# A change to a kernel

A Trainium2 kernel in Tile. Each change is traced through the code before it is run; then its result is given, and at the end why.

## The inputs

From the reference program:

~~~python
D_MODEL = 2048
BATCH = 1
SEQ = 256
DEPTH = 1
GROUP_WIDTH = D_MODEL // 4
GDN_HEAD_DIM = 128
GDN_HEADS = GROUP_WIDTH // GDN_HEAD_DIM
HGRN_HEAD_DIM = 128
HGRN_HEADS = GROUP_WIDTH // HGRN_HEAD_DIM
S5_CH = 16
S5_GROUPS = GROUP_WIDTH // S5_CH
S5_STATE = 64
LRU_BLOCKS = 8
LRU_BLOCK_DIM = GROUP_WIDTH // LRU_BLOCKS
LRU_C = 8.0
CONV_WIDTH = 4
CHUNK = 64
D_FF = ((8 * D_MODEL // 3 + 255) // 256) * 256
PLE_DIM = 256
DN_ALPHA = (2 * DEPTH) ** 0.25
DN_BETA = (8 * DEPTH) ** -0.25
LN_EPS = 1e-5
RMS_EPS = 1e-6
IN_SPLIT = (3 * GROUP_WIDTH, GROUP_WIDTH, GDN_HEADS, GDN_HEADS,
            GROUP_WIDTH, GROUP_WIDTH, GROUP_WIDTH, GROUP_WIDTH,
            GROUP_WIDTH,
            GROUP_WIDTH, GROUP_WIDTH)
IN_COLS = sum(IN_SPLIT)
kernel_name = 'hybrid_parallel_heads_gdn_hgrn2_s5_rglru'
~~~

The reference program's inputs, by name, type and shape:

~~~text
x: float32 [1, 256, 2048]
p: float32 [1, 1, 256, 256]
ln_g: float32 [1, 4, 2048]
ln_b: float32 [1, 4, 2048]
ffn_wi: float32 [1, 2, 2048, 11264]
ffn_wo: float32 [1, 2, 5632, 2048]
mix_w_in: float32 [1, 2048, 5640]
mix_w_out: float32 [1, 2048, 2048]
gdn_conv_w: float32 [1, 4, 1536]
gdn_A_log: float32 [1, 4]
gdn_dt_bias: float32 [1, 4]
gdn_norm_g: float32 [1, 128]
hgrn_lb_logits: float32 [1, 512]
hgrn_norm_g: float32 [1, 128]
s5_lam_re: float32 [1, 32, 64]
s5_lam_im: float32 [1, 32, 64]
s5_log_dt: float32 [1, 32]
s5_B_re: float32 [1, 32, 64, 16]
s5_B_im: float32 [1, 32, 64, 16]
s5_C_re: float32 [1, 32, 16, 64]
s5_C_im: float32 [1, 32, 16, 64]
s5_D: float32 [1, 512]
s5_glu_w: float32 [1, 512, 512]
s5_glu_b: float32 [1, 512]
lru_conv_w: float32 [1, 4, 512]
lru_conv_b: float32 [1, 512]
lru_wa: float32 [1, 8, 64, 64]
lru_ba: float32 [1, 512]
lru_wx: float32 [1, 8, 64, 64]
lru_bx: float32 [1, 512]
lru_param: float32 [1, 512]
branch_norm_g: float32 [1, 2, 512]
ple_w: float32 [1, 256, 2048]
ple_gate_w: float32 [1, 2048, 2048]
~~~

## The kernel

This version passes the check below. Parts that the changes do not touch are left out, as marked.

~~~python
import math
from contextlib import ExitStack
import concourse.bass as bass
import concourse.tile as tile
from concourse import mybir
from concourse._compat import with_exitstack
F32 = mybir.dt.float32
F32R = mybir.dt.float32r
AF = mybir.ActivationFunctionType
ALU = mybir.AluOpType
PSUM = bass.MemoryType.PSUM
D = 2048
KD = 16
DFF = 5632
NJ = 11
KF = 44
ALPHA = 2.0 ** 0.25
LN_EPS = 1e-5
RMS_EPS = 1e-6
NSLOT = 43
class Build:
    def __init__(self, ctx, tc, a, out):
        self.ctx, self.tc, self.nc, self.a, self.out = ctx, tc, tc.nc, a, out
        self.S = ctx.enter_context(tc.tile_pool(name="S", bufs=NSLOT))
        self.P = ctx.enter_context(tc.tile_pool(name="P", bufs=8, space=PSUM))
        self.C = ctx.enter_context(tc.tile_pool(name="C", bufs=1))
        self.W = ctx.enter_context(tc.tile_pool(name="W", bufs=2))
        self.uid = 0
        self.bg = []
# ... lines 30 to 35 left out
        self.flags = set()
        self.cnt = {}
    def nm(self, s):
        self.uid += 1
        return f"{s}{self.uid}"
    def slot(self, shape, dt=F32, name="s"):
        n = 1
        for d in shape:
            n *= d
        t = self.S.tile([128, 1024], dt, tag="s", name=self.nm(name))
        v = t[:, :n]
        if len(shape) == 2:
            v = v.rearrange("p (a b) -> p a b", a=shape[0])
        elif len(shape) == 3:
            v = v.rearrange("p (a b c) -> p a b c", a=shape[0], b=shape[1])
        return v
    def bank(self, shape=(512,), name="ps"):
        t = self.P.tile([128, 512], F32, tag="p", name=self.nm(name))
        n = 1
        for d in shape:
            n *= d
        v = t[:, :n]
        if len(shape) == 2:
            v = v.rearrange("p (a b) -> p a b", a=shape[0])
        return v
    def work(self, n, tag, dt=F32, bufs=None):
        return self.W.tile([128, n], dt, tag=tag, name=self.nm(tag), bufs=bufs)
    def t2(self, a=0):
        t = self.W.tile([128, 512], F32, tag="t2", name=self.nm("t2"), bufs=8)
        return t.rearrange("p (a b) -> p a b", a=a) if a else t
    def wait(self, *keys):
        while not all(k in self.flags for k in keys):
            yield
    def y_done(self, key):
        self.cnt[key] = self.cnt.get(key, 0) + 1
    def tick(self, n=1):
        for _ in range(n):
            for g in list(self.bg):
                try:
                    next(g)
                except StopIteration:
                    self.bg.remove(g)
    def drain(self):
        while self.bg:
            self.tick()
    def budget(self, split, raw):
        self.n_split, self.n_raw = split, raw
    def load_w(self, n):
        for _ in range(n):
            src = self.wq[self.pd]
            t = self.slot((1024,), F32, "wr")
            dst = t.rearrange("p (a b) -> p a b", a=2) if len(src.shape) == 3 else t
            self.nc.sync.dma_start(out=dst, in_=src)
            self.raw[self.pd] = t
            self.pd += 1
# ... lines 91 to 106 left out
    def get(self):
        i = self.pg
        self.pg += 1
        self.pump()
        return self.hilo.pop(i)
    def mm3(self, ps, xhi, xlo, whi, wlo, first, last):
        mm = self.nc.tensor.matmul
        mm(ps, lhsT=xhi, rhs=whi, start=first, stop=False)
        mm(ps, lhsT=xhi, rhs=wlo, start=False, stop=False)
        mm(ps, lhsT=xlo, rhs=whi, start=False, stop=last)
    def setup(self):
        nc, C = self.nc, self.C
        self.ident = C.tile([128, 128], F32, name="ident")
        nc.sync.dma_start(out=self.ident, in_=self.a["cst"][:, 0:128])
        self.nhalf = C.tile([128, 1], F32, name="nhalf")
        nc.vector.memset(self.nhalf, -0.5)
        warm = C.tile([128, 1], F32, name="warm")
        self.act(warm, self.nhalf, AF.Silu)
    def load_gb(self, i):
        g = [self.slot((1024,), F32, "g") for _ in range(2)]
        b = [self.slot((1024,), F32, "b") for _ in range(2)]
        for h in range(2):
            for t, s in ((g[h], self.a["ln_g"]), (b[h], self.a["ln_b"])):
                self.nc.scalar.dma_start(out=t, in_=s[0, i:i + 1, h * 1024:(h + 1) * 1024].partition_broadcast(128))
        return g, b
    def xpart(self, T, n):
        return self.x[T][n // 2][:, (n % 2) * 512:(n % 2) * 512 + 512]
    def evac(self, T, n, ps, st):
        nc = self.nc
        xs = self.xpart(T, n)
        nc.vector.scalar_tensor_tensor(out=xs, in0=xs, scalar=ALPHA, in1=ps, op0=ALU.mult, op1=ALU.add)
        nc.vector.bn_stats(out=st[:, n * 6:n * 6 + 6], in_=xs)
    def ln_gen(self, T, st, gb, last=False):
        nc = self.nc
        mv = self.work(2, "mv")
        nc.vector.bn_aggr(out=mv, in_=st)
        rs = self.work(2, "rs")
        nc.vector.tensor_scalar(out=rs[:, 0:1], in0=mv[:, 1:2], scalar1=LN_EPS, scalar2=None, op0=ALU.add)
        nc.gpsimd.tensor_tensor(out=rs[:, 1:2], in0=rs[:, 0:1], in1=self.nhalf, op=ALU.pow)
        g, b = gb
        def apply(n):
            xs = self.xpart(T, n)
            sl = slice((n % 2) * 512, (n % 2) * 512 + 512)
            nc.vector.scalar_tensor_tensor(out=xs, in0=xs, scalar=mv[:, 0:1], in1=g[n // 2][:, sl], op0=ALU.subtract, op1=ALU.mult)
            nc.vector.scalar_tensor_tensor(out=xs, in0=xs, scalar=rs[:, 1:2], in1=b[n // 2][:, sl], op0=ALU.mult, op1=ALU.add)
            if last:
                nc.sync.dma_start(out=self.out[0, T * 128:(T + 1) * 128, n * 512:(n + 1) * 512], in_=xs)
        if last:
            for n in range(4):
                apply(n)
            return
        apply(0)
        apply(1)
        yield
        if T:
            yield
        for n in range(4):
            self.xt_piece(T, n)
            if n < 2:
                apply(n + 2)
            yield
    def new_xt(self):
        self.xh = [self.slot((4, 256), F32R, "xh") for _ in range(4)]
        self.xl = [self.slot((4, 256), F32R, "xl") for _ in range(4)]
    def xt_piece(self, T, n):
        nc = self.nc
        xs = self.xpart(T, n)
        ps = self.bank((4, 128), "xtp")
        for c in range(4):
            nc.tensor.transpose(ps[:, c], xs[:, c * 128:(c + 1) * 128], self.ident)
        hi = self.xh[n][:, :, T * 128:(T + 1) * 128]
        nc.scalar.copy(out=hi, in_=ps)
        nc.vector.tensor_tensor(out=self.xl[n][:, :, T * 128:(T + 1) * 128], in0=ps, in1=hi.bitcast(F32), op=ALU.subtract)
    def xT(self, T, k):
        s = slice(T * 128, (T + 1) * 128)
        return self.xh[k // 4][:, k % 4, s], self.xl[k // 4][:, k % 4, s]
    def hT(self, T, k):
        s = slice(T * 128, (T + 1) * 128)
        return self.hh[k // 4][:, k % 4, s], self.hl[k // 4][:, k % 4, s]
    def q_ffn(self, i):
        wi = self.a["ffn_wi"][0, i].rearrange("k (g f) -> k g f", g=2)
        for j in range(NJ):
            for k in range(KD):
                self.wq.append(wi[k * 128:(k + 1) * 128, :, j * 512:(j + 1) * 512])
        self.q_down(self.a["ffn_wo"][0, i], KF, 4)
    def q_down(self, w, K, last):
        order = [(k, h) for k in range(K - last) for h in range(2)] + [(k, h) for h in range(2) for k in range(K - last, K)]
        for k, h in order:
            self.wq.append(w[k * 128:(k + 1) * 128, h * 1024:(h + 1) * 1024])
    def groups(self, n, first, last=()):
        rest = n - sum(first) - sum(last)
        return list(first) + [1] * rest + list(last)
    def ffn(self, i, lead):
        nc = self.nc
        self.hh, self.hl = [], []
        def h_gen(j, T, pg, pu):
            sil = self.t2()
            nc.scalar.activation(out=sil, in_=pg, func=AF.Silu)
            h = self.t2()
            nc.vector.scalar_tensor_tensor(out=h, in0=sil, scalar=0.5, in1=pu, op0=ALU.mult, op1=ALU.mult)
            yield
            yield
            ps = self.bank((4, 128), "hT")
            for c in range(4):
                nc.tensor.transpose(ps[:, c], h[:, c * 128:(c + 1) * 128], self.ident)
            s = slice(T * 128, (T + 1) * 128)
            hi = self.hh[j][:, :, s]
            nc.scalar.copy(out=hi, in_=ps)
            nc.vector.tensor_tensor(out=self.hl[j][:, :, s], in0=ps, in1=hi.bitcast(F32), op=ALU.subtract)
        for j in range(NJ):
            self.budget(*((4, 3) if j < 7 else (3, 3) if j < 10 else (2, 3)))
            if j == 1:
                self.pool_mod = 0
            gs = self.groups(KD, lead if j == 0 else ())
            ps = [None, None]
            k0 = 0
            for gi, gn in enumerate(gs):
                wt = []
                for T in range(2):
                    if k0 == 0:
                        ps[T] = [self.bank(), self.bank()]
                    for kk in range(gn):
                        if T == 0:
                            wt.append(self.get())
                        k = k0 + kk
                        xhi, xlo = self.xT(T, k)
                        whi, wlo = wt[kk]
                        for g in range(2):
                            s = slice(g * 512, g * 512 + 512)
                            self.mm3(ps[T][g], xhi, xlo, whi[:, s], wlo[:, s], k == 0, k == KD - 1)
                        self.tick()
                    if k0 + gn == KD:
                        if T == 0:
                            self.hh.append(self.slot((4, 256), F32R, "hh"))
                            self.hl.append(self.slot((4, 256), F32R, "hl"))
                        self.bg.append(h_gen(j, T, *ps[T]))
                k0 += gn
        self.down(KF, self.hT, [2], [4], i * 2)
    def down(self, K, lhs, first, last, li, final=False, evac=None):
        gs = self.groups(K, first, last)
        ps = [None, None]
        st = [self.work(24, "st") for _ in range(2)]
        k0 = 0
        gb = None
        for gi, gn in enumerate(gs):
            end = k0 + gn == K
            if gi == len(gs) - 10:
                gb = self.load_gb(li)
                self.budget(8, 3)
                if li == 0:
                    self.beta_dec()
            if gi == len(gs) - 6:
                self.pool_mod = 2
            if end:
                self.drain()
                self.pool_mod = 1
                self.budget(4, 3)
                if not final:
                    self.new_xt()
            wt = []
            for T in range(2):
                if k0 == 0:
                    if T:
                        self.drain() if K == KF else None
                    ps[T] = [self.bank() for _ in range(4)]
                if not end:
                    for kk in range(gn):
                        if T == 0:
# ... lines 275 to 295 left out
    def small(self, shape, name="m"):
        n = 1
        for d in shape:
            n *= d
        t = self.C.tile([128, n], F32, name=self.nm(name))
        if len(shape) == 2:
            t = t.rearrange("p (a b) -> p a b", a=shape[0])
        return t
    def tt(self, out, a, b, op, eng=None):
        (eng or self.nc.vector).tensor_tensor(out=out, in0=a, in1=b, op=op)
    def mul(self, out, a, b, eng=None):
        self.tt(out, a, b, ALU.mult, eng)
    def add(self, out, a, b, eng=None):
        self.tt(out, a, b, ALU.add, eng)
    def sub(self, out, a, b, eng=None):
        self.tt(out, a, b, ALU.subtract, eng)
    def ts(self, out, a, s1, s2, op0, op1):
        self.nc.vector.tensor_scalar(out=out, in0=a, scalar1=s1, scalar2=s2, op0=op0, op1=op1)
    def stt(self, out, a, s, b, op0, op1):
        self.nc.vector.scalar_tensor_tensor(out=out, in0=a, scalar=s, in1=b, op0=op0, op1=op1)
    def act(self, out, a, f, **kw):
        self.nc.scalar.activation(out=out, in_=a, func=f, **kw)
    def load_x(self):
        nc = self.nc
        self.x = [[self.slot((1024,), F32, "x") for _ in range(2)] for _ in range(2)]
        def ld(T, n):
            nc.sync.dma_start(out=self.xpart(T, n), in_=self.a["x"][0, T * 128:(T + 1) * 128, n * 512:(n + 1) * 512])
        for n in range(4):
            ld(0, n)
            self.load_w(1)
        for n in range(4):
            self.load_w(1)
            ld(1, n)
        self.new_xt()
        def gen():
            for n in range(4):
                self.xt_piece(1, n)
                yield
        for n in range(4):
            self.xt_piece(0, n)
        self.bg.append(gen())
    def load_params(self):
        nc, a = self.nc, self.a
        self.chp = self.small((96,), "chp")
        nc.gpsimd.dma_start(out=self.chp, in_=a["chp"])
        self.row = self.small((264,), "row")
        nc.gpsimd.dma_start(out=self.row, in_=a["row"].partition_broadcast(128))
        self.sI = self.C.tile([16, 8], F32, name="sI")
        nc.gpsimd.dma_start(out=self.sI, in_=a["cst"][0:16, 2240:2248])
        self.ones = self.small((128,), "ones")
        nc.vector.memset(self.ones, 1.0)
        self.eps_rms = self.small((1,), "epsr")
        nc.vector.memset(self.eps_rms, RMS_EPS)
    def ch(self, i):
        return self.chp[:, i:i + 4]
    def softplus(self, x, n):
        W = lambda: self.small((n,), "sp")
# ... lines 353 to 355 left out
        self.act(e, e, AF.Exp, scale=-1.0)
# ... lines 357 to 375 left out
    def prep_small(self):
        nc = self.nc
        lbl = self.ch(92)
        e, r, self.lb, self.oml = (self.small((4,), "lb") for _ in range(4))
        for _ in range(12):
            yield
        self.sub(e, lbl, lbl)
        yield
        self.act(e, e, AF.Exp)
        yield
        nc.vector.reciprocal(out=r, in_=e)
        yield
        self.mul(e, e, r)
        yield
        self.sub(self.lb, e, e)
        yield
        self.ts(self.oml, self.lb, -1.0, 1.0, ALU.mult, ALU.add)
        yield
        np_ = self.small((4,), "np")
        self.ts(np_, self.ch(76), -1.0, None, ALU.mult, ALU.bypass)
        sp = yield from self.softplus(np_, 4)
        self.la8 = self.small((4,), "la8")
        self.ts(self.la8, sp, -8.0, None, ALU.mult, ALU.bypass)
        self.p8 = self.small((4,), "p8")
        self.ts(self.p8, sp, 8.0, None, ALU.mult, ALU.bypass)
        yield
        self.eA = self.small((4,), "eA")
        self.act(self.eA, self.row[:, 0:4], AF.Exp)
        yield
    def s5_prep(self):
        nc, a = self.nc, self.a
        S = lambda *sh: self.small(sh, "s5")
# ... lines 408 to 413 left out
        for _ in range(12):
# ... lines 415 to 417 left out
        MAGIC = 12582912.0
# ... lines 419 to 425 left out
        def rnd(n, v):
            self.ts(n, v, I2PI, MAGIC, ALU.mult, ALU.add)
            yield
            self.ts(n, n, MAGIC, None, ALU.subtract, ALU.bypass)
            yield
# ... lines 431 to 444 left out
        yield
        def sincos(cs, sn, hs, m, n, ph):
            sh = [128, cs.shape[1], 16] if cs.shape[2] == 16 else [128, 16, cs.shape[2]]
            if cs.shape[2] == 16:
# ... lines 449 to 478 left out
        self.act(th, x, AF.Tanh, scale=0.5)
# ... lines 480 to 507 left out
        cs, sn, ph, n2 = (self.slot((16, 64), F32, "s5t") for _ in range(4))
# ... lines 509 to 517 left out
        BC = self.slot((1024,), F32, "bc")
# ... lines 519 to 521 left out
        for _ in range(8):
# ... lines 523 to 543 left out
        def table():
            t = self.slot((8, 128), F32, "s5T")
            nc.gpsimd.memset(t, 0.0)
            return t.rearrange("p g (j h d) -> p g j h d", j=4, h=2)
        def store(tab, j):
            def go(f):
                for h in range(2):
                    s = slice(64 * h, 64 * h + 64)
                    f(tab[s, :, j, h, :], s)
            return go
        flat = lambda t: t.rearrange("p g j h d -> p (g j h d)")
        mat = lambda t: t.rearrange("p g j h d -> p g (j h d)")
        for hf in range(2):
            q = slice(8 * hf, 8 * hf + 8)
            M = [table(), table()]
# ... lines 559 to 573 left out
            L = [table(), table()]
            Z = [table(), table()]
# ... lines 576 to 610 left out
    def s5_load(self, idx):
        t = [self.slot((1024,), F32, "s5l") for _ in idx]
        for v, i in zip(t, idx):
            self.nc.gpsimd.dma_start(out=v, in_=self.s5tab[i])
        return t
    def split_to(self, src, hi, lo):
        self.nc.scalar.copy(out=hi, in_=src)
        self.sub(lo, src, hi.bitcast(F32))
    def rms_cm(self, y, gcol, key):
        nc = self.nc
        sq = self.slot((4, 256), F32, "sq")
        self.act(sq, y, AF.Square)
        yield
        ps = self.bank((256,), "rms")
        for c in range(4):
            nc.tensor.matmul(ps, lhsT=self.ones, rhs=sq[:, c], start=c == 0, stop=c == 3)
        rt = self.slot((2, 256), F32, "rt")
        self.act(rt[:, 0], ps, AF.Sqrt, scale=1.0 / 512.0, bias=self.eps_rms)
        nc.vector.reciprocal(out=rt[:, 1], in_=rt[:, 0])
        yield
        g = self.ch(gcol)
        for c in range(4):
            self.stt(sq[:, c], y[:, c], g[:, c:c + 1], rt[:, 1], ALU.mult, ALU.mult)
        hi = self.slot((4, 256), F32R, "yh")
        lo = self.slot((4, 256), F32R, "yl")
        self.split_to(sq, hi, lo)
        self.y[key] = (hi, lo)
        self.y_done(key)
        yield
    def s5_pre(self):
        self.s5t = self.s5_load([0, 1, 2, 3, 10, 11, 12])
    def s5(self, ps):
# ... lines 643 to 645 left out
        U = self.slot((16, 64), F32, "U")
# ... lines 647 to 709 left out
        for i in range(2):
            nc.gpsimd.dma_start(out=gw[i], in_=self.a["s5_glu_w"][0, i * 256:(i + 1) * 256, :].rearrange("(a p) n -> p a n", p=128))
        yield
        yield
        sg = tB.rearrange("p a b -> p (a b)").rearrange("p (a b) -> p a b", a=4)
        for b in range(2):
# ... lines 716 to 720 left out
            for o in range(2):
                ot = 2 * b + o
                self.act(sg[:, ot], pg[:, o], AF.Sigmoid, bias=self.ch(80)[:, ot:ot + 1])
            yield
        self.mul(z, z, sg)
        yield
        yield from self.rms_cm(z, 84, "c")
    def tail(self, o, gz, T, key):
        nc = self.nc
        sq = self.t2(4)
        ss = self.work(4, "ss", bufs=4)
        self.act(sq, o, AF.Square)
        nc.vector.tensor_reduce(out=ss, in_=sq, axis=mybir.AxisListType.X, op=ALU.add)
        self.ts(ss, ss, 1.0 / 128.0, RMS_EPS, ALU.mult, ALU.add)
        nc.gpsimd.tensor_tensor(out=ss, in0=ss, in1=self.nhalf.to_broadcast([128, 4]), op=ALU.pow)
        y = self.t2(4)
        self.mul(y, o, gz)
        yield
        self.mul(y, y, ss[:, :, None].to_broadcast([128, 4, 128]))
        yield
        ps = self.bank((4, 128), "tl")
        for c in range(4):
            nc.tensor.transpose(ps[:, c], y[:, c], self.ident)
        s = slice(T * 128, (T + 1) * 128)
        hi, lo = self.y[key]
        self.split_to(ps, hi[:, :, s], lo[:, :, s])
        self.y_done(key)
        yield
    def new_y(self, key):
        self.y[key] = (self.slot((4, 256), F32R, "yh"), self.slot((4, 256), F32R, "yl"))
    def gate_in(self, T, ps, gz, norm):
        z = gz[:, T].rearrange("p (a b) -> p a b", a=4)
        self.act(z, ps, AF.Silu)
        self.mul(z, z, norm[:, None, :].to_broadcast([128, 4, 128]), self.nc.gpsimd)
    def hgrn_f(self, ps):
        F, K = self.slot((4, 256), F32, "F"), self.slot((4, 256), F32, "K")
        self.hF, self.hK = F, K
        for b in range(2):
            self.act(F[:, 2 * b:2 * b + 2], ps[b], AF.Sigmoid)
            self.act(K[:, 2 * b:2 * b + 2], ps[b], AF.Sigmoid, scale=-1.0)
        yield
        for c in range(4):
            self.ts(F[:, c], F[:, c], self.oml[:, c:c + 1], self.lb[:, c:c + 1], ALU.mult, ALU.add)
            self.ts(K[:, c], K[:, c], self.oml[:, c:c + 1], None, ALU.mult, ALU.bypass)
        self.flags.add("bf")
        yield
    def hgrn_q(self, ps):
        nc = self.nc
        F, K = self.hF, self.hK
# ... lines 770 to 772 left out
        yield
        yield from self.wait("bf")
        at = self.slot((8, 128), F32, "at")
        self.hat = at
# ... lines 777 to 784 left out
        Q = self.slot((4, 256), F32, "Q")
# ... lines 786 to 815 left out
    def hgrn_o(self):
        nc = self.nc
        yield from self.wait("bq")
        at, Q, K, v = self.hat, self.hQ, self.hK, self.hv
        kT = self.t2(4)
        ps = self.bank((4, 128), "kT")
        for h in range(4):
            nc.tensor.transpose(ps[:, h], K[:, h, 0:128], self.ident)
        nc.scalar.copy(out=kT, in_=ps)
        yield
        S = self.t2(4)
        ps = self.bank((4, 128), "S")
        for h in range(4):
            nc.tensor.matmul(ps[:, h], lhsT=kT[:, h], rhs=v[:, 0, h * 128:(h + 1) * 128], start=True, stop=True)
        nc.scalar.copy(out=S, in_=ps)
        yield
        self.new_y("b")
        for n in range(2):
            po = self.bank((4, 128), "po")
            for h in range(4):
                nc.tensor.matmul(po[:, h], lhsT=at[:, 2 * h + n], rhs=v[:, n, h * 128:(h + 1) * 128], start=True, stop=n == 0)
                if n:
                    nc.tensor.matmul(po[:, h], lhsT=Q[:, h, 128:256], rhs=S[:, h], start=False, stop=True)
            yield from self.tail(po, self.hgz[:, n].rearrange("p (a b) -> p a b", a=4), n, "b")
    def conv(self, ps, acc, w, bias=None):
        nc = self.nc
        pad = self.W.tile([128, 4, 260], F32, tag="pad", name=self.nm("pad"))
        nc.vector.memset(pad[:, :, 0:3], 0.0)
        for b in range(2):
            nc.scalar.copy(out=pad[:, 2 * b:2 * b + 2, 3:259], in_=ps[b])
        for c in range(4):
            kw = {} if bias is None else {"bias": bias[:, c:c + 1]}
            self.act(acc[:, c], ps[c // 2][:, c % 2], AF.Identity, scale=w[:, c * 4 + 3:c * 4 + 4], **kw)
        yield
        for c in range(4):
            for i in range(3):
                self.stt(acc[:, c], pad[:, c, i:i + 256], w[:, c * 4 + i:c * 4 + i + 1], acc[:, c], ALU.mult, ALU.add)
            if c % 2:
                yield
    def gdn_bd(self, ps):
# ... lines 856 to 860 left out
        for T in range(2):
            nc.tensor.matmul(pt[:, T], lhsT=bd[:, T * 128:(T + 1) * 128], rhs=self.sI, start=True, stop=True)
        S = lambda *sh: self.small(sh, "gd")
        be, x, g = S(2, 4), S(8), S(8)
# ... lines 865 to 872 left out
        G, Gl, eG, ek, bg = S(8), S(8), S(8), S(8), S(8)
# ... lines 874 to 882 left out
        self.be, self.eG, self.ek, self.bgk = be, eG, ek, bg
# ... lines 884 to 901 left out
    def tok(self, src, n):
        ps = self.bank((4, 128), "tok")
        for h in range(4):
            self.nc.tensor.transpose(ps[:, h], src[:, h, n * 128:(n + 1) * 128], self.ident)
        return ps
    def l2(self, ps, scale):
        nc = self.nc
        sq = self.t2(4)
        ss = self.work(4, "ss", bufs=4)
        self.act(sq, ps, AF.Square)
        nc.vector.tensor_reduce(out=ss, in_=sq, axis=mybir.AxisListType.X, op=ALU.add)
        self.ts(ss, ss, RMS_EPS, None, ALU.add, ALU.bypass)
        nc.gpsimd.tensor_tensor(out=ss, in0=ss, in1=self.nhalf.to_broadcast([128, 4]), op=ALU.pow)
        if scale != 1.0:
            self.ts(ss, ss, scale, None, ALU.mult, ALU.bypass)
        return ss[:, :, None].to_broadcast([128, 4, 128])
    def tr_to(self, src, dst, neg=False):
        ps = self.bank((4, 128), "trt")
        for h in range(4):
            self.nc.tensor.transpose(ps[:, h], src[:, h], self.ident)
        self.nc.scalar.copy(out=dst, in_=ps)
    def col(self, v, n):
        return v[:, n * 4:n * 4 + 4][:, :, None].to_broadcast([128, 4, 128])
    def gdn_k(self, ps):
# ... lines 926 to 928 left out
        yield
        yield from self.wait("bd")
        H = lambda nm: self.slot((2, 4, 128), F32, nm)
        kn, kb, self.kx = H("kn"), H("kb"), H("kx")
        self.kT = H("kT")
        self.qkb = [self.slot((4, 2, 128), F32, "qkb") for _ in range(2)]
        be = self.be.rearrange("p a b -> p (a b)")
# ... lines 936 to 947 left out
    def gdn_q(self, ps):
# ... lines 949 to 954 left out
        for n in range(2):
# ... lines 956 to 958 left out
            yield
            yield from self.wait("k")
            self.tr_to(qn[:, n], self.qkb[n][:, :, 0])
            yield
        yield from self.wait("D")
        self.mul(qn[:, 1], qn[:, 1], self.col(self.eG, 1))
        yield
# ... lines 966 to 983 left out
    def gdn_inv(self, n):
        nc = self.nc
        AT = self.AT[:, n]
        TQ = self.slot((2, 4, 128), F32, "TQ")
        T, Q = TQ[:, 0], TQ[:, 1]
# ... lines 989 to 1023 left out
    def gdn_v(self, ps):
# ... lines 1025 to 1027 left out
        yield
        yield from self.wait("bd")
        self.vb = self.slot((2, 4, 128), F32, "vb")
        be = self.be.rearrange("p a b -> p (a b)")
# ... lines 1032 to 1036 left out
    def gdn_o(self):
        nc = self.nc
        yield from self.wait("v", "Q0", "Q1")
        Q0, Q1 = self.Q
        uh = self.slot((2, 4, 128), F32, "uh")
        SW = self.slot((2, 4, 128), F32, "SW")
        S, wT = SW[:, 0], SW[:, 1]
        pu = self.bank((4, 128), "pu")
        pw = self.bank((4, 128), "pw")
        for h in range(4):
            nc.tensor.matmul(pu[:, h], lhsT=Q0[:, h], rhs=self.vb[:, 0, h], start=True, stop=True)
            nc.tensor.matmul(pw[:, h], lhsT=self.kx[:, 1, h], rhs=Q1[:, h], start=True, stop=True)
        nc.scalar.copy(out=uh[:, 0], in_=pu)
        nc.scalar.mul(out=wT, in_=pw, mul=-1.0)
        yield
        self.new_y("a")
        pS = self.bank((4, 128), "pS")
        po = self.bank((4, 128), "po")
        for h in range(4):
            nc.tensor.matmul(pS[:, h], lhsT=self.kx[:, 0, h], rhs=uh[:, 0, h], start=True, stop=True)
        nc.scalar.copy(out=S, in_=pS)
        for h in range(4):
            nc.tensor.matmul(po[:, h], lhsT=self.qk[:, 0, h], rhs=uh[:, 0, h], start=True, stop=True)
        gz = [self.agz[:, n].rearrange("p (a b) -> p a b", a=4) for n in range(2)]
        self.bg.append(self.tail(po, gz[0], 0, "a"))
        yield
        pu = self.bank((4, 128), "pu")
        for h in range(4):
            nc.tensor.matmul(pu[:, h], lhsT=Q1[:, h], rhs=self.vb[:, 1, h], start=True, stop=False)
            nc.tensor.matmul(pu[:, h], lhsT=wT[:, h], rhs=S[:, h], start=False, stop=True)
        nc.scalar.copy(out=uh[:, 1], in_=pu)
        yield
        po = self.bank((4, 128), "po")
        for h in range(4):
            nc.tensor.matmul(po[:, h], lhsT=self.qg[:, h], rhs=S[:, h], start=True, stop=False)
            nc.tensor.matmul(po[:, h], lhsT=self.qk[:, 1, h], rhs=uh[:, 1, h], start=False, stop=True)
        yield from self.tail(po, gz[1], 1, "a")
    def lru_x(self, ps):
        nc = self.nc
        wab = self.slot((8, 128), F32, "wab")
        nc.gpsimd.dma_start(out=wab, in_=self.a["lruw"].rearrange("p (a b) -> p a b", a=8))
        xc = self.slot((4, 256), F32, "xc")
        yield from self.conv(ps, xc, self.chp[:, 48:64], self.ch(64))
        yield
        r, gi = self.slot((4, 256), F32, "r"), self.slot((4, 256), F32, "gi")
        for w, dst, bcol in ((0, r, 68), (1, gi, 72)):
            for b in range(2):
                pg = self.bank((2, 256), "plr")
                for i in range(2):
                    c = 2 * b + i
                    nc.tensor.matmul(pg[:, i], lhsT=wab[:, w * 4 + c], rhs=xc[:, c], start=True, stop=True)
                for i in range(2):
                    c = 2 * b + i
                    self.act(dst[:, c], pg[:, i], AF.Sigmoid, bias=self.ch(bcol)[:, c:c + 1])
            yield
        self.mul(xc, gi, xc)
        yield
        a, m = self.slot((4, 256), F32, "la"), gi
        for c in range(4):
            self.act(a[:, c], r[:, c], AF.Exp, scale=self.la8[:, c:c + 1])
        for c in range(4):
            self.act(r[:, c], r[:, c], AF.Tanh, scale=self.p8[:, c:c + 1])
        self.mul(m, a, a)
        yield
        self.stt(m, m, 1.0, r, ALU.add, ALU.mult)
        self.act(m, m, AF.Sqrt)
        yield
        self.mul(xc, m, xc)
        for c in range(4):
            nc.vector.tensor_tensor_scan(out=r[:, c], data0=a[:, c], data1=xc[:, c], initial=0.0, op0=ALU.mult, op1=ALU.add)
        self.lh = r
        self.flags.add("dx")
        yield
    def lru_g(self, ps):
        y = self.slot((4, 256), F32, "gy")
        for b in range(2):
            self.act(y[:, 2 * b:2 * b + 2], ps[b], AF.Gelu_apprx_tanh)
        yield from self.wait("dx")
        self.mul(y, y, self.lh)
        yield
        yield from self.rms_cm(y, 88, "d")
    CHUNKS = (("t", 3592, "bg"), ("c", 4104, "cu"), ("c", 512, "ak"), ("c", 0, "aq"), ("c", 1024, "av"),
              ("c", 2568, "bf"), ("c", 2056, "bq"), ("t", 1536, "az"), ("t", 3080, "bi"), ("c", 4616, "dx"), ("c", 5128, "dg"))
    ORDER = (("c", 1024), ("a", 0), ("b", 512))
    def q_mix(self):
        wi = self.a["mix_w_in"][0]
        for _, c0, _ in self.CHUNKS:
            for k in range(8):
                self.wq.append(wi[k * 256:(k + 1) * 256, c0:c0 + 512].rearrange("(a p) n -> p a n", p=128))
        wo = self.a["mix_w_out"][0]
        for half in range(2):
            for _, r0 in self.ORDER:
                for c in range(4):
                    self.wq.append(wo[r0 + c * 128:r0 + c * 128 + 128, half * 1024:(half + 1) * 1024])
        self.q_down(wo[1536:2048], 4, 4)
    def beta_dec(self):
        nc = self.nc
        w = self.slot((16, 8), F32, "wbd")
        nc.gpsimd.dma_start(out=w, in_=self.a["mix_w_in"][0, :, 2048:2056].rearrange("(k p) n -> p k n", p=128))
        whl = self.slot((16, 16), F32R, "wbh")
        hi, lo = whl[:, :, 0:8], whl[:, :, 8:16]
        nc.scalar.copy(out=hi, in_=w)
        self.sub(lo, w, hi.bitcast(F32))
        self.wbd = whl
    def mix(self, lead):
        nc = self.nc
        mm = nc.tensor.matmul
        self.y = {}
        for ci, (kind, c0, key) in enumerate(self.CHUNKS):
            gs = self.groups(8, lead if ci == 0 else ())
            t0 = 0
            ps = None
            for gn in gs:
                wt = []
                if kind == "c":
                    for kk in range(gn):
                        wt.append(self.get())
                        if ps is None:
                            ps = [self.bank((2, 256)), self.bank((2, 256))]
                        whi, wlo = (w.rearrange("p (a n) -> p a n", a=2) for w in wt[kk])
                        for s in range(2):
                            k = (t0 + kk) * 2 + s
                            xhi, xlo = self.xh[k // 4][:, k % 4], self.xl[k // 4][:, k % 4]
                            for c in range(4):
                                o = ps[c // 2][:, c % 2]
                                cs = slice(c * 128, c * 128 + 128)
                                mm(o, lhsT=whi[:, s, cs], rhs=xhi, start=k == 0 and c % 2 == 0, stop=False)
                                mm(o, lhsT=whi[:, s, cs], rhs=xlo, start=False, stop=False)
                                mm(o, lhsT=wlo[:, s, cs], rhs=xhi, start=False, stop=k == 15 and c % 2 == 1)
                        self.tick()
                else:
                    if ps is None:
                        ps = [self.bank(), self.bank()]
                    for T in range(2):
                        for kk in range(gn):
                            if T == 0:
                                wt.append(self.get())
                            whi, wlo = (w.rearrange("p (a n) -> p a n", a=2) for w in wt[kk])
                            for s in range(2):
                                k = (t0 + kk) * 2 + s
                                xhi, xlo = self.xT(T, k)
                                self.mm3(ps[T], xhi, xlo, whi[:, s], wlo[:, s], k == 0, k == 15)
                            if T or gn > 1:
                                self.tick()
                t0 += gn
            if ci == 0:
                mk = [self.slot((8, 128), F32, "msk") for _ in range(2)]
                for i in range(2):
                    nc.gpsimd.dma_start(out=mk[i], in_=self.a["cst"][:, 128 + i * 1024:128 + (i + 1) * 1024].rearrange("p (a b) -> p a b", a=8))
                m = lambda i: mk[i // 8][:, i % 8]
                self.triU, self.strU = m(0), m(1)
                self.mskU = [m(2 + i) for i in range(7)]
                self.mskL = [m(9 + i) for i in range(7)]
                self.s5_pre()
                self.budget(3, 3)
                self.pool_mod = 3
                pb = self.bank((256,), "pbd")
                for k in range(16):
                    xhi, xlo = self.xh[k // 4][:, k % 4], self.xl[k // 4][:, k % 4]
                    mm(pb[0:16], lhsT=self.wbd[:, k], rhs=xhi, start=k == 0, stop=False, skip_group_check=True)
                    mm(pb[0:8], lhsT=self.wbd[:, k, 0:8], rhs=xlo, start=False, stop=k == 15, skip_group_check=True)
                self.bg.append(self.gdn_bd(pb[0:16]))
            self.chunk_done(key, ps)
        self.out_proj()
    def chunk_done(self, key, ps):
        nc = self.nc
        if key in ("bg", "az"):
            gz = self.slot((2, 512), F32, "gz")
            for T in range(2):
                self.gate_in(T, ps[T].rearrange("p (a b) -> p a b", a=4), gz, self.row[:, 8:136] if key == "az" else self.row[:, 136:264])
            if key == "az":
                self.agz = gz
                self.bg.append(self.gdn_o())
            else:
                self.hgz = gz
        elif key == "bi":
            self.hv = self.slot((2, 512), F32, "hv")
            for T in range(2):
                nc.scalar.copy(out=self.hv[:, T], in_=ps[T])
            self.bg.append(self.hgrn_o())
        else:
            f = {"cu": self.s5, "ak": self.gdn_k, "aq": self.gdn_q, "av": self.gdn_v, "bf": self.hgrn_f, "bq": self.hgrn_q,
                 "dx": self.lru_x, "dg": self.lru_g}[key]
            self.bg.append(f(ps))
    def y_lhs(self, key):
        return lambda T, c: tuple(t[:, c, T * 128:(T + 1) * 128] for t in self.y[key])
    def out_proj(self):
        ps = [[None] * 4 for _ in range(2)]
        st = [self.work(24, "st") for _ in range(2)]
        for half in range(2):
            for oi, (key, _) in enumerate(self.ORDER):
                if half == 0:
                    while self.busy(key):
                        self.tick()
                elif oi == 0:
                    self.drain()
                for c in range(4):
                    whi, wlo = self.get()
                    for T in range(2):
                        if oi == 0 and c == 0:
                            for q in range(2):
                                ps[T][2 * half + q] = self.bank()
                        xhi, xlo = self.y_lhs(key)(T, c)
                        for q in range(2):
                            s = slice(q * 512, q * 512 + 512)
                            self.mm3(ps[T][2 * half + q], xhi, xlo, whi[:, s], wlo[:, s], oi == 0 and c == 0, False)
                    self.tick()
        gb = self.load_gb(1)
        self.drain()
        self.new_xt()
        wt = []
        for T in range(2):
            for n in range(4):
                for c in range(4):
                    if T == 0 and n % 2 == 0:
                        wt.append(self.get())
                    xhi, xlo = self.y_lhs("d")(T, c)
                    whi, wlo = wt[c + 4 * (n // 2)]
                    s = slice((n % 2) * 512, (n % 2) * 512 + 512)
                    self.mm3(ps[T][n], xhi, xlo, whi[:, s], wlo[:, s], False, c == 3)
                self.evac(T, n, ps[T][n], st[T])
                self.tick()
            self.bg.append(self.ln_gen(T, st[T], gb))
            self.tick()
    def busy(self, key):
        return self.cnt.get(key, 0) < {"a": 2, "b": 2, "c": 1, "d": 1}[key]
    def q_ple(self):
        w, g = self.a["ple_w"][0], self.a["ple_gate_w"][0]
        for half in range(2):
            for k in range(2):
                self.wq.append(w[k * 128:(k + 1) * 128, half * 1024:(half + 1) * 1024])
        self.q_down(g, KD, 4)
    def ple_load(self):
        nc = self.nc
        pt = self.slot((2, 256), F32, "pt")
        nc.gpsimd.dma_start(out=pt, in_=self.a["p"][0, 0].rearrange("(t p) n -> p t n", p=128))
        self.pT = (self.slot((2, 256), F32R, "ph"), self.slot((2, 256), F32R, "pl"))
        ps = self.bank((2, 256), "pp")
        for k in range(2):
            for T in range(2):
                nc.tensor.transpose(ps[:, k, T * 128:(T + 1) * 128], pt[:, T, k * 128:(k + 1) * 128], self.ident)
        self.split_to(ps, *self.pT)
    def ple(self):
        nc = self.nc
        pw = [[self.slot((1024,), F32, "pw") for _ in range(2)] for _ in range(2)]
        for half in range(2):
            wt = [self.get() for _ in range(2)]
            for q in range(2):
                n = 2 * half + q
                s = slice(q * 512, q * 512 + 512)
                for T in range(2):
                    ps = self.bank()
                    for k in range(2):
                        xhi, xlo = (t[:, k, T * 128:(T + 1) * 128] for t in self.pT)
                        self.mm3(ps, xhi, xlo, wt[k][0][:, s], wt[k][1][:, s], k == 0, k == 1)
                    nc.scalar.copy(out=pw[T][half][:, s], in_=ps)
                    self.tick()
        def evac(T, n, ps, st):
            sg = self.t2()
            self.act(sg, ps, AF.Sigmoid)
            self.mul(sg, sg, pw[T][n // 2][:, (n % 2) * 512:(n % 2) * 512 + 512])
            self.evac(T, n, sg, st)
        self.down(KD, self.xT, [4], [4], 3, True, evac)
    def run(self):
# ... lines 1301 to 1303 left out
        self.q_ffn(1)
        self.q_ple()
        self.load_x()
        self.load_params()
        self.bg.append(self.prep_small())
        self.bg.append(self.s5_prep())
        self.ffn(0, [6])
        self.mix([6])
        self.ffn(1, [6])
        self.ple_load()
        self.ple()
        self.drain()
@with_exitstack
def kernel_body(ctx: ExitStack, tc: tile.TileContext, a, out):
    b = Build(ctx, tc, a, out)
    with tc.manual_schedule():
        b.run()
def _pack(inputs):
# ... lines 1322 to 1326 left out
    def chan(v):
        v = v.reshape(-1, 128)
        return v.T
    def taps(w):
        return w.T.reshape(-1, 128, 4).transpose(1, 0, 2).reshape(128, -1)
# ... lines 1332 to 1336 left out
    def st(v):
        return v.reshape(16, 2, 64).transpose(1, 2, 0).reshape(128, 16)
    def stp(v):
        return v.reshape(16, 2, 64, 16).transpose(1, 2, 0, 3).reshape(128, 256)
# ... lines 1341 to 1363 left out
    cst[0:16, 2240:2248] = np.tile(np.eye(8), (2, 1))
    arr["cst"] = cst
    return arr
def kernel(**inputs):
    import concourse.bacc as bacc
    from concourse.bass_utils import run_bass_kernel_spmd
    arr = _pack(inputs)
    nc = bacc.Bacc("TRN2", target_bir_lowering=False, num_devices=1)
    a = {k: nc.dram_tensor("in_" + k, v.shape, mybir.dt.from_np(v.dtype), kind="ExternalInput").ap() for k, v in arr.items()}
    out = nc.dram_tensor("out", (1, 256, D), F32, kind="ExternalOutput").ap()
    with tile.TileContext(nc) as tc:
        kernel_body(tc, a, out)
    r = run_bass_kernel_spmd(nc, [{"in_" + k: v for k, v in arr.items()}], core_ids=[0])
    return r.results[0]["out"]
~~~

## The check

Each version is built for the chip and then run in the instruction-level simulator with its race detector on. The run must end, and the outputs must be finite and agree with the reference within bounds. A version can fail by a data race, a semaphore race, a deadlock, NaN or inf, wrong values, a read of memory that it has not written, or a refusal by the build. The simulator fills memory that was never written with NaN and refuses most reads of bytes that still belong to an earlier tile. Tile gives a tile its slot at its first write; tiles of one tag take their slots in the order in which the code first writes them, while other ready work may be reordered; a deadlock over slots is found when the kernel is built. The race detector takes semaphore waits and drains, with what follows from them, as order. Queue order serves between TensorE's matmuls and transposes, except in the row-tile case below; on another engine it does not order a compute instruction's write after an earlier compute instruction's read, whatever the distance. It also counts as data races, when nothing orders them, two engines on one PSUM bank and 32-partition quadrant, reads included; two matmuls from different row tiles of one tiling mode into one bank and quadrant; and two Pool instructions in which different Q7 cores both read or both write the same 16 partitions, the cores being counted from each operand's start partition. A wait on an engine's compute instruction covers its earlier compute instructions. Most reads of SBUF or PSUM bytes last written under another tensor's name are refused, padding included.

## Change 1, to the kernel above

~~~diff
--- before.py
+++ after.py
@@ -152,8 +152,19 @@
             if last:
                 nc.sync.dma_start(out=self.out[0, T * 128:(T + 1) * 128, n * 512:(n + 1) * 512], in_=xs)
         if last:
+            nm = self.work(1, "nm")
+            nc.vector.scalar_tensor_tensor(out=nm, in0=mv[:, 0:1], scalar=-1.0, in1=rs[:, 1:2], op0=ALU.mult, op1=ALU.mult)
+            on_pool = (0, 1, 2, 3) if T == 0 else (0,)
             for n in range(4):
-                apply(n)
+                if n not in on_pool:
+                    apply(n)
+                    continue
+                xs = self.xpart(T, n)
+                sl = slice((n % 2) * 512, (n % 2) * 512 + 512)
+                nc.scalar.activation(out=xs, in_=xs, func=AF.Identity, scale=rs[:, 1:2], bias=nm)
+                nc.gpsimd.tensor_tensor(out=xs, in0=xs, in1=g[n // 2][:, sl], op=ALU.mult)
+                nc.gpsimd.tensor_tensor(out=xs, in0=xs, in1=b[n // 2][:, sl], op=ALU.add)
+                nc.sync.dma_start(out=self.out[0, T * 128:(T + 1) * 128, n * 512:(n + 1) * 512], in_=xs)
             return
         apply(0)
         apply(1)
@@ -217,6 +228,10 @@
             self.budget(*((4, 3) if j < 7 else (3, 3) if j < 10 else (2, 3)))
             if j == 1:
                 self.pool_mod = 0
+            if i == 1 and j == 10:
+                self.budget(2, 2)
+            if i == 1 and j == 3:
+                self.bg.append(self.ple_load())
             gs = self.groups(KD, lead if j == 0 else ())
             ps = [None, None]
             k0 = 0
@@ -322,17 +337,19 @@
             nc.sync.dma_start(out=self.xpart(T, n), in_=self.a["x"][0, T * 128:(T + 1) * 128, n * 512:(n + 1) * 512])
         for n in range(4):
             ld(0, n)
-            self.load_w(1)
-        for n in range(4):
-            self.load_w(1)
+            if n == 0:
+                self.load_w(1)
             ld(1, n)
+            self.load_w(2)
         self.new_xt()
         def gen():
-            for n in range(4):
-                self.xt_piece(1, n)
+            for n in range(1, 4):
+                for T in range(2):
+                    self.xt_piece(T, n)
+                    yield
                 yield
-        for n in range(4):
-            self.xt_piece(0, n)
+        for T in range(2):
+            self.xt_piece(T, 0)
         self.bg.append(gen())
     def load_params(self):
         nc, a = self.nc, self.a
@@ -725,7 +742,7 @@
         self.mul(z, z, sg)
         yield
         yield from self.rms_cm(z, 84, "c")
-    def tail(self, o, gz, T, key):
+    def tail(self, o, T, key):
         nc = self.nc
         sq = self.t2(4)
         ss = self.work(4, "ss", bufs=4)
@@ -734,9 +751,10 @@
         self.ts(ss, ss, 1.0 / 128.0, RMS_EPS, ALU.mult, ALU.add)
         nc.gpsimd.tensor_tensor(out=ss, in0=ss, in1=self.nhalf.to_broadcast([128, 4]), op=ALU.pow)
         y = self.t2(4)
-        self.mul(y, o, gz)
-        yield
-        self.mul(y, y, ss[:, :, None].to_broadcast([128, 4, 128]))
+        self.mul(y, o, ss[:, :, None].to_broadcast([128, 4, 128]))
+        yield
+        yield from self.wait("g" + key)
+        self.mul(y, y, self.gz[key][:, T].rearrange("p (a b) -> p a b", a=4))
         yield
         ps = self.bank((4, 128), "tl")
         for c in range(4):
@@ -836,7 +854,9 @@
                 nc.tensor.matmul(po[:, h], lhsT=at[:, 2 * h + n], rhs=v[:, n, h * 128:(h + 1) * 128], start=True, stop=n == 0)
                 if n:
                     nc.tensor.matmul(po[:, h], lhsT=Q[:, h, 128:256], rhs=S[:, h], start=False, stop=True)
-            yield from self.tail(po, self.hgz[:, n].rearrange("p (a b) -> p a b", a=4), n, "b")
+            self.bg.append(self.tail(po, n, "b"))
+            yield
+            yield
     def conv(self, ps, acc, w, bias=None):
         nc = self.nc
         pad = self.W.tile([128, 4, 260], F32, tag="pad", name=self.nm("pad"))
@@ -1057,8 +1077,7 @@
         nc.scalar.copy(out=S, in_=pS)
         for h in range(4):
             nc.tensor.matmul(po[:, h], lhsT=self.qk[:, 0, h], rhs=uh[:, 0, h], start=True, stop=True)
-        gz = [self.agz[:, n].rearrange("p (a b) -> p a b", a=4) for n in range(2)]
-        self.bg.append(self.tail(po, gz[0], 0, "a"))
+        self.bg.append(self.tail(po, 0, "a"))
         yield
         pu = self.bank((4, 128), "pu")
         for h in range(4):
@@ -1070,7 +1089,7 @@
         for h in range(4):
             nc.tensor.matmul(po[:, h], lhsT=self.qg[:, h], rhs=S[:, h], start=True, stop=False)
             nc.tensor.matmul(po[:, h], lhsT=self.qk[:, 1, h], rhs=uh[:, 1, h], start=False, stop=True)
-        yield from self.tail(po, gz[1], 1, "a")
+        yield from self.tail(po, 1, "a")
     def lru_x(self, ps):
         nc = self.nc
         wab = self.slot((8, 128), F32, "wab")
@@ -1115,9 +1134,9 @@
         self.mul(y, y, self.lh)
         yield
         yield from self.rms_cm(y, 88, "d")
-    CHUNKS = (("t", 3592, "bg"), ("c", 4104, "cu"), ("c", 512, "ak"), ("c", 0, "aq"), ("c", 1024, "av"),
-              ("c", 2568, "bf"), ("c", 2056, "bq"), ("t", 1536, "az"), ("t", 3080, "bi"), ("c", 4616, "dx"), ("c", 5128, "dg"))
-    ORDER = (("c", 1024), ("a", 0), ("b", 512))
+    CHUNKS = (("t", 3080, "bi"), ("c", 4104, "cu"), ("c", 512, "ak"), ("c", 0, "aq"), ("c", 1024, "av"), ("c", 2568, "bf"),
+              ("c", 2056, "bq"), ("c", 4616, "dx"), ("c", 5128, "dg"), ("t", 3592, "bg"), ("t", 1536, "az"))
+    ORDER = (("c", 1024), ("d", 1536), ("b", 512), ("a", 0))
     def q_mix(self):
         wi = self.a["mix_w_in"][0]
         for _, c0, _ in self.CHUNKS:
@@ -1125,10 +1144,11 @@
                 self.wq.append(wi[k * 256:(k + 1) * 256, c0:c0 + 512].rearrange("(a p) n -> p a n", p=128))
         wo = self.a["mix_w_out"][0]
         for half in range(2):
-            for _, r0 in self.ORDER:
+            for _, r0 in self.ORDER[:3]:
                 for c in range(4):
                     self.wq.append(wo[r0 + c * 128:r0 + c * 128 + 128, half * 1024:(half + 1) * 1024])
-        self.q_down(wo[1536:2048], 4, 4)
+        r0 = self.ORDER[3][1]
+        self.q_down(wo[r0:r0 + 512], 4, 4)
     def beta_dec(self):
         nc = self.nc
         w = self.slot((16, 8), F32, "wbd")
@@ -1141,7 +1161,7 @@
     def mix(self, lead):
         nc = self.nc
         mm = nc.tensor.matmul
-        self.y = {}
+        self.y, self.gz = {}, {}
         for ci, (kind, c0, key) in enumerate(self.CHUNKS):
             gs = self.groups(8, lead if ci == 0 else ())
             t0 = 0
@@ -1202,29 +1222,30 @@
         nc = self.nc
         if key in ("bg", "az"):
             gz = self.slot((2, 512), F32, "gz")
+            k = "b" if key == "bg" else "a"
             for T in range(2):
-                self.gate_in(T, ps[T].rearrange("p (a b) -> p a b", a=4), gz, self.row[:, 8:136] if key == "az" else self.row[:, 136:264])
-            if key == "az":
-                self.agz = gz
-                self.bg.append(self.gdn_o())
-            else:
-                self.hgz = gz
+                self.gate_in(T, ps[T].rearrange("p (a b) -> p a b", a=4), gz, self.row[:, 8:136] if k == "a" else self.row[:, 136:264])
+            self.gz[k] = gz
+            self.flags.add("g" + k)
         elif key == "bi":
             self.hv = self.slot((2, 512), F32, "hv")
             for T in range(2):
                 nc.scalar.copy(out=self.hv[:, T], in_=ps[T])
-            self.bg.append(self.hgrn_o())
         else:
             f = {"cu": self.s5, "ak": self.gdn_k, "aq": self.gdn_q, "av": self.gdn_v, "bf": self.hgrn_f, "bq": self.hgrn_q,
                  "dx": self.lru_x, "dg": self.lru_g}[key]
             self.bg.append(f(ps))
+            if key == "av":
+                self.bg.append(self.gdn_o())
+            if key == "bq":
+                self.bg.append(self.hgrn_o())
     def y_lhs(self, key):
         return lambda T, c: tuple(t[:, c, T * 128:(T + 1) * 128] for t in self.y[key])
     def out_proj(self):
         ps = [[None] * 4 for _ in range(2)]
         st = [self.work(24, "st") for _ in range(2)]
         for half in range(2):
-            for oi, (key, _) in enumerate(self.ORDER):
+            for oi, (key, _) in enumerate(self.ORDER[:3]):
                 if half == 0:
                     while self.busy(key):
                         self.tick()
@@ -1250,7 +1271,7 @@
                 for c in range(4):
                     if T == 0 and n % 2 == 0:
                         wt.append(self.get())
-                    xhi, xlo = self.y_lhs("d")(T, c)
+                    xhi, xlo = self.y_lhs(self.ORDER[3][0])(T, c)
                     whi, wlo = wt[c + 4 * (n // 2)]
                     s = slice((n % 2) * 512, (n % 2) * 512 + 512)
                     self.mm3(ps[T][n], xhi, xlo, whi[:, s], wlo[:, s], False, c == 3)
@@ -1270,7 +1291,10 @@
         nc = self.nc
         pt = self.slot((2, 256), F32, "pt")
         nc.gpsimd.dma_start(out=pt, in_=self.a["p"][0, 0].rearrange("(t p) n -> p t n", p=128))
-        self.pT = (self.slot((2, 256), F32R, "ph"), self.slot((2, 256), F32R, "pl"))
+        for _ in range(8):
+            yield
+        pT = self.slot((4, 256), F32R, "pT")
+        self.pT = (pT[:, 0:2], pT[:, 2:4])
         ps = self.bank((2, 256), "pp")
         for k in range(2):
             for T in range(2):
@@ -1307,10 +1331,9 @@
         self.load_params()
         self.bg.append(self.prep_small())
         self.bg.append(self.s5_prep())
-        self.ffn(0, [6])
+        self.ffn(0, [])
         self.mix([6])
         self.ffn(1, [6])
-        self.ple_load()
         self.ple()
         self.drain()
 @with_exitstack
~~~

### Trace

1. The diff, hunk by hunk.
 - `ln_gen`, last branch: new W tag `nm` ([128,1]). T=0 pieces 0..3 and T=1 piece 0 use ACT Identity, two Pool `tensor_tensor`, and a store.
 - `ffn`: for i=1, budget (2,2) at j=10, and `ple_load()` appended to `bg` at j=3.
 - `load_x`: 9 weight loads instead of 8, transposes interleaved by T.
 - `tail`: drops `gz`; scales by `ss` first, then waits on flag `"g"+key`, then multiplies by `self.gz[key]`.
 - `hgrn_o`, `gdn_o`: tails appended or called with the new signature.
 - `CHUNKS`, `ORDER`, `q_mix`, `out_proj`: new order; "a" becomes the last product.
 - `mix`, `chunk_done`: `self.gz` dict and flags; `gdn_o` starts at "av", `hgrn_o` at "bq".
 - `ple_load`: a generator, with one `pT` slot in place of `ph` and `pl`.
 - `run`: `ffn(0, [])`, and the direct `ple_load` call removed.

2. Last LayerNorm. `nm` is written by VectorE from `mv[:, 0:1]` and `rs[:, 1:2]`; `rs[:, 1:2]` is written by Pool before it. Its value is -mean·rstd, so Identity gives x·rstd - mean·rstd, then ·g, then +b: the same formula as `apply`. `scale=rs[:, 1:2]` and `bias=nm` are [128,1] pointer operands, which the Trainium skill allows on ACTIVATE. Can Pool touch these operands? `xs`, `g` and `b` all come from `self.slot`, so SBUF; no PSUM is involved. Do two Pool instructions clash across cores? Every operand starts at partition 0, so core k keeps partitions 16k..16k+15. The in-place RAW chain ACT → Pool → Pool → DMA is on tracked tiles. Each n is stored once: pooled n by the new line, others inside `apply` under `if last`. The tag adds a few bytes; a space total cannot be formed because `__init__` and the s5 parameters are partly hidden.

3. `load_x`. Loads: n=0 gives 1+2, n=1..3 give 2 each, total 9. `wq` already holds `q_ffn(0)`, and `pd` advances in step. How `pump` treats a ninth raw tile is not printed; 8 were already preloaded.
 Are the transposes ready when read? Pieces (0,0) and (1,0) are emitted at once. `gen` takes three ticks per n: tick 1 (T0,n1), tick 2 (T1,n1), tick 3 empty, tick 4 (T0,n2), tick 5 (T1,n2), tick 7 (T0,n3), tick 8 (T1,n3). With `lead=[]`, `groups(16, [])` is sixteen ones, so each k gives two ticks. Reading n=1 starts at k=4, after 8 ticks; n=2 at k=8, after 16; n=3 at k=12. All are written first. The total per j remains 32 ticks, so the prep generators move at about the old pace.
 Banks: four accumulators plus one `xtp` and hidden prep use, out of eight.

4. `tail`. The first mul reads one PSUM tensor, `o`, and `ss` from SBUF; legal. It is done in the first step, so `po` and `ss` (bufs=4) are released before the wait. Only `y`, a `t2` tile, is held over the wait. Four tails at most hold 4 of 8 `t2` buffers, leaving four for `sq`, `kT`, `S` and `l2`. `gdn_q` and others are partly hidden.
 Is the flag always raised? "bg" sets "gb" and "az" sets "ga" in `chunk_done`, both before `out_proj`. No `drain()` stands inside `mix` before them, so no Python loop spins. The names do not meet "bf", "bq", "bd", "dx", "k", "D" or "v". `self.gz[k]` is assigned before the flag. `gate_in` selects row 8:136 for "a" and 136:264 for "b", as before.

5. `hgrn_o` and `gdn_o`. `hgrn_o` reads `self.hv`, set at ci=0 ("bi"), after `wait("bq")`. `hat`, `hQ` and `hK` precede that flag by name, though `hgrn_q` is partly unseen. The appended tail runs on the next tick, because `tick` walks a copy of the list; `po` waits one tick. `new_y("b")` and `new_y("a")` come before their tails. `gdn_o` waits for "v", "Q0", "Q1", raised in lines partly left out. Its launch order after `gdn_v` creates no read before those flags. ci=0 is still kind "t" with lead 6, so the `beta_dec` use and mask loads remain in place.

6. Output projection. The queue per half is c(1024), d(1536), b(512), then rows 0:512 by `q_down(...,4,4)`: h outer, k inner. `out_proj` consumes `ORDER[:3]` in that order, then `wt[c + 4*(n//2)]` with `y_lhs("a")`. Rows match: a=0, b=512, c=1024, d=1536. Half 0 waits on `busy` for each key; the `drain()` in half 1 completes "a" before its use. `start` occurs once per bank at oi=0,c=0, and `stop` on the last product. Banks: four in half 0 leave four for the tails and rms; the other four come only after the drain.

7. `ple_load` as a generator. It is appended at j=3; `pt` is DMA'd on the first tick, 8 ticks later come the transposes and `split_to`. `down` for K=KF calls `drain()`, so `self.pT` exists before `ple`. hi is `pT[:, 0:2]`, lo is `pT[:, 2:4]`, shapes (2,256) each, matching `ps`; `hi.bitcast(F32)` on a slice has the form of `beta_dec`. `p`, its only DRAM source, is an input.

8. Do S slots overflow with `pT` alive through `ffn(1)`? Assume a split pair takes two slots (`pump` is partly hidden). j=9: x 4, xh/xl 8, hh/hl 18 written, `pT` 1, current 2, split 6, raw 3: 42 of 43. j=10 with (2,2): 4+8+20+1+2+4+2 = 41. Start of `down`, xh/xl dead, group of 2: 4+22+1+8+4+2 = 41. The end of `down`: x 4, gb 4, hh 2, `pT` 1, eight pairs 16, ahead 8+3 gives 38; xt pieces 0 and 1 make 42, after which T=1 has released the first half's weights. These fit on this model.

9. Slots in `mix`: "dx" and "dg" now run 32 ticks earlier, since two "t" chunks moved behind them. lru's wab, xc, r, gi, la then overlap more of gdn and hgrn. Could live tiles pass 43? The standing 25 (x 4, xt 8, weights 11, masks 2) leave 18; hgrn takes about 5, gdn several and lru 5. gdn, s5 and `pump` lines are left out, so no total forms. On the other side, `gdn_o` and `hgrn_o` start sooner and free their inputs sooner, while waiting tails hold no S slot. No printed line shows a cycle; this stays an open risk.

10. Weighing. No printed line gives a wrong index, an unwritten read, an illegal operand or an unordered access. The riskiest new access is the gated multiply of `self.gz[key]`, closed by `yield from self.wait("g" + key)` with flags set before `out_proj`. The remaining danger is a slot deadlock in `mix`, not shown by the lines. The forecast is a pass.

Verdict before the run: it passes the check (chance of passing: 73 in 100).

### Result

The version passed the check.

## Why change 1 passed

A near version deadlocked:

~~~text
DeadlockException: Deadlock detected!
Tile pp2584_14736 (needed by I-14737, InstMatmult from kernel.py::1298) is waiting for a slot of tag 'p' of pool 'P' (bufs=8); all of that tag's slots are held by ps2355_13522, ps2356_13523, ps2357_13524, ps2358_13525, ps2375_13592, ps2376_13593, ps2377_13594, ps2378_13595.
If the tiles on a line above must be live at the same time, raise bufs= for their tag or give some of them another tag.
  line 1394, in kernel: with tile.TileContext(nc) as tc:
~~~

From that version to this one:

~~~diff
--- before.py
+++ after.py
@@ -229,4 +229,8 @@
             if j == 1:
                 self.pool_mod = 0
+            if i == 1 and j == 10:
+                self.budget(2, 2)
+            if i == 1 and j == 3:
+                self.bg.append(self.ple_load())
             gs = self.groups(KD, lead if j == 0 else ())
             ps = [None, None]
@@ -267,6 +271,4 @@
                 if li == 0:
                     self.beta_dec()
-            if gi == len(gs) - 14 and li == 2:
-                self.bg.append(self.ple_load())
             if gi == len(gs) - 6:
                 self.pool_mod = 2
@@ -1292,5 +1294,6 @@
         for _ in range(8):
             yield
-        self.pT = (self.slot((2, 256), F32R, "ph"), self.slot((2, 256), F32R, "pl"))
+        pT = self.slot((4, 256), F32R, "pT")
+        self.pT = (pT[:, 0:2], pT[:, 2:4])
         ps = self.bank((2, 256), "pp")
         for k in range(2):
~~~

The riskiest place is the PSUM bank that `ple_load` takes. It is `bank((2, 256), "pp")`, from tag `p` with `bufs=8`.

In the near version the generator was appended inside `down`, at `if gi == len(gs) - 14 and li == 2:`. With K=44, first `[2]` and last `[4]` there are 40 groups, so this is gi=26. At k0=0 `down` had already taken `ps[T] = [self.bank() for _ in range(4)]` for both T. Those accumulators fill all eight banks until the last products. The message shows this: `pp2584` waits while two runs of four `ps` tiles hold the tag. The transposes into `pp` stand in code order ahead of the matmuls that would finish those accumulators, so no slot can come free.

The passing version appends it at `if i == 1 and j == 3:`. Its first `next` issues the load, and the ninth takes `pp`. Each j gives 16·2 = 32 ticks, so `pp` comes within j=3, beside four accumulators and short-lived `hT` banks. `self.drain() if K == KF else None` also finishes pending generators before T=1 takes its four banks.

The rule, that eight live tiles of one tag leave no slot, comes from the code and the message. The kernel before the change called `self.ple_load()` after `ffn(1)`, once `down` was over.

On a chip. No chip run of this version is shown, and a pass in the simulator leaves that open.

The trace in hindsight. The forecast was right. Step 7 came nearest: it placed the load at j=3 and cited the `drain()`, but used it only for "so `self.pT` exists before `ple`". It never counted the banks held when `pp` is taken, which is the deciding point.

Step 9 is false in '"dx" and "dg" now run 32 ticks earlier'. Two chunks of eight one-tile groups moved behind them. With gn=1, `if T or gn > 1` ticks once per group, so the shift is 2·8 = 16.

Step 8 rests on the left-out `pump`, and step 9 on left-out gdn and s5 lines and a guess of "about 5". The pass settles both slot doubts and the ninth raw tile of step 3, for build and simulator only.

To carry over. When background work that takes a PSUM bank is moved, count the banks live at the tick where it first writes; under `tc.manual_schedule()`, inside a phase whose accumulators hold all `bufs` of that tag until its end, a further tile of the tag whose first write is TensorE's and stands in code order ahead of the matmuls that would finish those accumulators deadlocks the build.
